# A change to a kernel

A Trainium2 kernel in raw Bass. Each change is traced through the code before it is run; then its result is given, and at the end why.

## The inputs

From the reference program:

~~~python
D_MODEL = 2048
BATCH = 1
SEQ = 256
DEPTH = 2
DEC_BATCH = 8
DEC_SEQ = 4
PAST_LEN = 2048
PAGE_SIZE = 128
PLE_DIM = 256
CONV_W = 4
CHUNK = 64
EPS = 1e-6
GDN_HEAD = 128
GDN_QK_HEADS = D_MODEL // GDN_HEAD
GDN_V_HEADS = 2 * GDN_QK_HEADS
GDN_REP = GDN_V_HEADS // GDN_QK_HEADS
GDN_QK_W = GDN_QK_HEADS * GDN_HEAD
GDN_V_W = GDN_V_HEADS * GDN_HEAD
GDN_CONV_DIM = 2 * GDN_QK_W + GDN_V_W
GDN_IN = GDN_CONV_DIM + GDN_V_W + 2 * GDN_V_HEADS
SSD_D_INNER = 2 * D_MODEL
SSD_HEAD = 64
SSD_HEADS = SSD_D_INNER // SSD_HEAD
SSD_STATE = 128
SSD_GROUPS = 8
SSD_HPG = SSD_HEADS // SSD_GROUPS
SSD_GN = SSD_GROUPS * SSD_STATE
SSD_CONV_DIM = SSD_D_INNER + 2 * SSD_GN
SSD_IN = SSD_D_INNER + SSD_CONV_DIM + SSD_HEADS
SSD_NORM_GROUP = SSD_D_INNER // SSD_GROUPS
N_GDN_LAYERS = (DEPTH + 1) // 2
N_SSD_LAYERS = DEPTH // 2
kernel_name = "gdn_mamba2_hybrid_decode_step"
~~~

The reference program's inputs, by name, type and shape:

~~~text
x_prompt: float32 [1, 256, 2048]
x_sample: float32 [8, 4, 2048]
state_gdn: float32 [1, 8, 32, 128, 128]
cache_gdn_conv: float32 [1, 8, 3, 8192]
state_ssd: float32 [1, 8, 64, 64, 128]
cache_ssd_conv: float32 [1, 8, 3, 6144]
p_prompt: float32 [2, 1, 256, 256]
p_sample: float32 [2, 8, 4, 256]
norm_w: float32 [2, 2048]
gdn_w_in: float32 [1, 2048, 12352]
gdn_conv_w: float32 [1, 4, 8192]
gdn_A_log: float32 [1, 32]
gdn_dt_bias: float32 [1, 32]
gdn_norm_w: float32 [1, 128]
gdn_w_out: float32 [1, 4096, 2048]
ssd_w_in: float32 [1, 2048, 10304]
ssd_conv_w: float32 [1, 4, 6144]
ssd_conv_b: float32 [1, 6144]
ssd_A_log: float32 [1, 64]
ssd_dt_bias: float32 [1, 64]
ssd_D: float32 [1, 64]
ssd_norm_w: float32 [1, 4096]
ssd_w_out: float32 [1, 4096, 2048]
ple_w_proj: float32 [2, 256, 2048]
ple_w_gate: float32 [2, 2048, 2048]
ple_norm_w: float32 [2, 2048]
final_norm_w: float32 [2048]
~~~

## The kernel

This version passes the check below. Parts that the changes do not touch are left out, as marked.

~~~python
from contextlib import ExitStack
import concourse.bass as bass
from concourse import mybir
F32 = mybir.dt.float32
F32R = mybir.dt.float32r
ALU = mybir.AluOpType
ACT = mybir.ActivationFunctionType
AXIS = mybir.AxisListType
P = 128
D_MODEL = 2048
KT = D_MODEL // P
SEQ = 256
DEC_B, DEC_T = 8, 4
NS = DEC_B * DEC_T
T = SEQ + NS
CH = 128
NC = SEQ // CH
CONV_W = 4
# ... lines 19 to 22 left out
GH = 16
# ... lines 24 to 28 left out
UP, UC, US = PRE, PRE + SEQ, PRE + SEQ + PRE * DEC_B
UW = US + NS
# ... lines 31 to 36 left out
T_GPRO = 0
T_GLOOP = T_GPRO + 6
T_GEND = T_GLOOP + 6 * (GH - 1)
T_O1 = T_GEND + 2
# ... lines 41 to 43 left out
T_SLOOP = T_SPRO + 7
T_SEND = T_SLOOP + 10 * (SG - 1)
# ... lines 46 to 50 left out
N_ROUND, N_REST = N_HALF // 4, N_HALF % 4
C_NORM, C_PLE, C_FINAL, C_GNORM = 0, 32, 64, 80
C_GDT, C_GA, C_SDT, C_SA = 81, 82, 83, 84
C_SND = 85
# ... lines 55 to 61 stand in the diff
K_ROW = 16
K_SEL = 32
K_I8 = 64
# ... lines 65 to 75 left out
class Order:
    def __init__(self, eng, sem):
        self.eng, self.sem, self.base, self.n, self.m, self.per = eng, sem, 0, 0, 0, 0
    def enter(self, m, per):
        assert self.n == 0 or self.per == 0
        self.base, self.n, self.m, self.per = self.base + self.n, 0, m, per
    def leave(self, times):
        assert self.n == self.per, (self.n, self.per)
        self.base, self.n, self.m, self.per = self.base + self.per * times, 0, 0, 0
    def link(self, ins):
        self.n += 1
        ins.then_inc(self.sem, 1)
        self.eng.wait_ge(self.sem, self.m * self.per + (self.base + self.n))
def build(nc, weights, x_in, p_in, prm_in, cst_in, gpack, spack, gstate, sstate,
          y_out, gconv_out, sconv_out, gst_p, gst_s, sst_p, sst_s,
          g_rows, s_rows, h_spill, G_DVE, G_ACT, S_DVE, S_ACT):
    with ExitStack() as ctx:
        def sb(name, shape, dt=F32):
            return ctx.enter_context(nc.sbuf_tensor(name, shape, dt))
        def sem(name):
            return ctx.enter_context(nc.semaphore(name))
# ... lines 97 to 108 left out
        psj = [ctx.enter_context(nc.psum_tensor(f"psj{i}", [P, 512], F32)) for i in range(2)]
        psA, psB, psC, psD, psE, psF = (
            ctx.enter_context(nc.psum_tensor(f"ps{c}", [P, 512], F32)) for c in "ABCDEF")
        def carve(sizes):
            out, at = {}, 0
            for name, n in sizes:
                out[name] = arena[:, at:at + n]
                at += n
            assert at <= ARENA, at
            return out
        ident, ones = cst[:, K_ID, :], cst[:, K_ONE, :]
        bmask = cst[0:NS, K_BM, 0:DEC_B]
# ... lines 121 to 129 stand in the diff
                    ("QKS", 2 * NS)])
        gU = ga["U"].rearrange("p (i u) -> p i u", i=4)
        gCR = ga["CR"].rearrange("p (i t) -> p i t", i=4)
        gKN = ga["KN"].rearrange("p (i t) -> p i t", i=2)
# ... lines 134 to 140 stand in the diff
        gco = ga["co"].rearrange("p (i c) -> p i c", i=4)
        gcc = ga["cc"].rearrange("p (k c j) -> p k c j", k=4, c=NC)
        gEG = ga["EG"].rearrange("p (j c) -> p j c", j=2)
        gscc = ga["scc"].rearrange("p (k j) -> p k j", k=5)
        gINS, gSTS = ga["MS"][0:NS, 0:NS], ga["MS"][0:NS, NS:2 * NS]
        gDT = ga["DT"][:, 0:512].rearrange("p (u t) -> p u t", u=4)
        gDTS = ga["DT"][:, 512:512 + 2 * NS].rearrange("p (j t) -> p j t", j=2)
        gAT, gP, gQK, gVB, gVN, gVND = (
            ga[n].rearrange("p (u t) -> p u t", u=4) for n in ("AT", "PP", "QK", "VB", "VN", "VND"))
        gTS = ga["TS"][0:NS, :]
        gATS, gNS, gAS, gBS, gQKS = (
# ... lines 152 to 162 left out
        gVNS, gVNDS = hf[0:NS, 2816:3072], hf[:, 3072:3328]
# ... lines 164 to 209 left out
        took_act = sem("took_act")
# ... lines 211 to 216 left out
        def S(name):
            if name not in sems:
                sems[name] = sem(name)
            return sems[name]
# ... lines 221 to 258 left out
        def _(pe):
            def project(m, per, t0, e, fresh=None):
                hc = 2 * t0 + e // 4
                if e % 4 == 0:
                    pe.wait_ge(wl_ready, m * (2 * per) + (hc + 1))
# ... lines 264 to 273 left out
            def col_sum(out, rhs, start=True, stop=True):
                return pe.matmul(out, ones, rhs, start=start, stop=stop)
# ... lines 276 to 281 left out
            def norm_sum(n):
                for kt in range(KT):
                    pe.wait_ge(S("hsq"), n + kt + 1)
                    mm = col_sum(psA[:, 0:T], dSQ[:, kt % 2, :], start=(kt == 0), stop=(kt == KT - 1))
# ... lines 286 to 303 stand in the diff
                        pe.matmul(psC[:, c * CH:(c + 1) * CH], k_c, k_c, start=True, stop=True)
                        pe.matmul(psC[:, 256 + c * CH:256 + (c + 1) * CH], k_c, q_c, start=True, stop=True)
                    pe.matmul(psE[0:NS, 0:2 * NS], gKN[:, 1, SEQ:T], gKN[:, 0:2, SEQ:T], start=True, stop=True) \
                        .then_inc(S("g_tok"), 1)
                if e == 5:
                    pe.wait_ge(S("g_e1"), m + 1)
                    for c in range(NC):
                        for j in range(2):
# ... lines 312 to 325 stand in the diff
                        mm = halves(psC, slice(u * 64, (u + 1) * 64), gAT[:, u, :], half(gDE[:, 0], lv, 0)[:, u])
                    mm.then_inc(S("g_p"), 1)
                def inv_q(lv):
# ... lines 329 to 333 left out
                    for u in range(4):
                        mm = halves(psE, slice(u * 64, (u + 1) * 64), gP[:, u, :], half(gDE[:, 1], lv, 1)[:, u])
                    mm.then_inc(S("g_qe"), 1)
                for lv in range(6):
                    if e == 7 + 2 * lv:
# ... lines 339 to 350 stand in the diff
                    mm.then_inc(S("g_sample_pe"), 1)
                if e == 18:
# ... lines 353 to 361 left out
                    mm.then_inc(S("g_sample_pe"), 1)
# ... lines 363 to 380 left out
                if e == 22:
# ... lines 382 to 385 left out
                    mm.then_inc(S("g_sample_pe"), 1)
                if e == 23:
                    pe.wait_ge(S("g_vnd"), m * 2 + 1)
                    pe.matmul(psE[:, 0:2 * P], gKT[:, 0, :], ga["VND"][:, 0:2 * P], start=True, stop=True) \
                        .then_inc(S("g_s"), 1)
                    for j in range(2):
                        pe.matmul(psF[:, j * P:(j + 1) * P], gQK[:, j, :], gVN[:, j, :], start=True, stop=True)
                if e == 25:
                    pe.wait_ge(S("g_s1"), m + 1)
                    pe.matmul(psC[:, 2 * P:4 * P], gKN[:, 1, CH:2 * CH], ga["S1"], start=True, stop=True) \
                        .then_inc(S("g_ks"), 1)
                if e == 26:
                    for j in range(2):
                        mm = pe.matmul(psD[NS:2 * NS, 256 + j * P:256 + (j + 1) * P], gQKS[:, j, :],
                                       gVNS[:, j * P:(j + 1) * P], start=True, stop=True)
                    mm.then_inc(S("g_sample_pe"), 1)
# ... lines 402 to 407 stand in the diff
                        .then_inc(S("g_s"), 1)
                    for j in range(2):
                        o = psF[:, (2 + j) * P:(3 + j) * P]
                        pe.matmul(o, gQD[:, j, :], gS1[:, j, :], start=True, stop=False)
                        mm = pe.matmul(o, gQK[:, 2 + j, :], gVN[:, 2 + j, :], start=False, stop=True)
# ... lines 413 to 418 stand in the diff
                            rows = slice(NS * g, NS * g + NS)
# ... lines 420 to 427 stand in the diff
                            pe.transpose(psE[:, at:at + CH], gON[:, 2 * c + j, :], ident)
                    for j in range(2):
# ... lines 430 to 438 stand in the diff
            for k in range(6):
                if k >= 2:
                    bank_wait_act(0, 0, T_GPRO + k, T_GPRO, TA_G)
                for e in range(8):
# ... lines 443 to 448 stand in the diff
                    src = HRG[0:GV, (7, 6, 4, 5)[n], c * CH:(c + 1) * CH]
                    at = (n * NC + c) * GV
                    mm = pe.transpose(psD[:, at:at + GV], src, ident[0:GV, 0:GV])
# ... lines 452 to 457 left out
            with pe.Fori(0, GH - 1) as m:
                for e in range(48):
                    if e % 8 == 0:
                        bank_wait_act(m, 6, T_GLOOP + e // 8, T_GPRO, TA_G)
# ... lines 462 to 464 left out
            for e in range(48):
                k = e // 8
                if e % 8 == 0:
                    if k < 4:
                        bank_wait_act(0, 0, T_GEND + k, T_GPRO, TA_G)
# ... lines 470 to 497 left out
            def ple(tp, te, xp, xe, td, ta, hs, es, hq):
# ... lines 499 to 520 left out
                col_sum(psB[:, 0:T], dSQ[:, (KT - 1) % 2, :], start=False, stop=True).then_inc(S("ess"), 1)
                def add_sum(i, k):
                    pe.wait_ge(S("hsq"), i * 2 + (hq + k - 1))
                    col_sum(psA[:, 0:T], dSQ[:, k, :], start=False, stop=False).then_inc(S("hss"), 1)
# ... lines 525 to 528 left out
                for k in range(2, 4):
                    pe.wait_ge(took_act, ta + k - 1)
# ... lines 531 to 533 left out
                    col_sum(psA[:, 0:T], dSQ[:, k % 2, :], start=(k == 2), stop=False).then_inc(S("hss"), 1)
                with pe.Fori(2, KT // 2) as i:
                    for k in range(2):
                        pe.wait_ge(took_act, i * 2 + (ta + k - 1))
# ... lines 538 to 540 left out
                for k in range(2):
                    pe.wait_ge(S("hsq"), hq + 15 + k)
                    col_sum(psA[:, 0:T], dSQ[:, k, :], start=False, stop=(k == 1)).then_inc(S("hss"), 1)
            out_proj(T_O1, X0["ob1"], TD_O1, 4)
            ple(T_P1, T_E1, X0["p1"], X0["e1"], TD_P1, TA_E1, 16, 0, 16)
            def ssd_mix(m, e):
                if e == 21:
                    pe.wait_ge(S("s_cv"), m + 1)
                    pe.wait_ge(S("s_yd"), m + 1)
                    for c in range(NC):
                        pe.transpose(psA[:, c * P:(c + 1) * P], sCV[:, 0, c * CH:(c + 1) * CH], ident)
                        bank = (psB, psC)[c]
# ... lines 553 to 645 left out
        def _(act):
            ao = Order(act, act_order)
            def upper(m, per, hc):
                act.wait_ge(w_in[hc % 4], m * (4 * per) + 16 * (hc // 4 + 1))
                if hc >= 4:
                    act.wait_ge(half_done, m * per + (hc - 3))
                act.activation(wh[:, hc % 4], ring[:, hc % 4], ACT.Copy).then_inc(wh_ready, 1)
            def ahead(m, per, t):
                upper(m, 2 * per, 2 * t)
                upper(m, 2 * per, 2 * t + 1)
            def tile_wait(m, per, t):
                act.wait_ge(half_done, m * (2 * per) + 2 * t + 2)
            def split_x(src, n, t0):
                if t0:
                    act.wait_ge(half_done, 2 * t0)
                for kt in range(n):
                    act.activation(xh[:, kt, :], src(kt), ACT.Copy).then_inc(xh_ready, 1)
            def normed_x(base, t0, t_next):
# ... lines 664 to 668 left out
                for kt in range(KT):
# ... lines 670 to 672 left out
                    act.activation(xh[:, kt, :], dTM[:, kt % 2, :], ACT.Copy).then_inc(xh_ready, 1)
            def softplus_rows(n, dtc, ac, tile_t, pre, took):
                tile_wait(0, 0, tile_t)
                act.activation(HRG[0:n, 0, :], psj[tile_t % 2][0:n, 0:T], ACT.Identity,
                               bias=prm[0:n, dtc:dtc + 1]).then_inc(took_act, 1)
                ahead(0, 0, tile_t + 2)
                act.wait_ge(took_act, took + 1)
                ao.link(act.activation(HRG[0:n, 1, :], HRG[0:n, 0, :], ACT.Abs))
                act.activation(small[0:n, 2:3], prm[0:n, ac:ac + 1], ACT.Exp)
                act.activation(HRG[0:n, 1, :], HRG[0:n, 1, :], ACT.Exp, scale=-1.0).then_inc(S(pre + "exp"), 1)
# ... lines 683 to 691 left out
            act.dma_start(gpc[:, 0, :], gpack[0, 0]).then_inc(S("g_pq_in"), 16)
# ... lines 693 to 701 left out
            def take_u(i, U):
                return lambda bank: (act.activation(U[:, i, UP:UC], bank[:, 0:SEQ], ACT.Copy),
                                     act.activation(U[:, i, US:UW], bank[:, SEQ:T], ACT.Copy))[1]
            def g_load_rows(m):
                act.dma_start(ga["R"], g_rows[m].partition_broadcast(P)).then_inc(S("g_r_in"), 16)
# ... lines 707 to 710 left out
            def g_decays(m):
                act.wait_ge(S("g_dtx"), m + 1)
                act.wait_ge(S("g_r_in"), m * 16 + 16)
                for c in range(NC):
                    for j in range(2):
                        act.activation(gDT[:, 2 * c + j, :], gR[:, j, 0, c * CH:(c + 1) * CH], ACT.Relu,
                                       bias=gcc[:, 1, c, j:j + 1], scale=-1.0)
                for j in range(2):
                    ins = act.activation(gDTS[:, j, :], gR[:, j, 0, SEQ:T], ACT.Relu, bias=gscc[:, 1, j:j + 1],
                                         scale=-1.0)
                ao.link(ins)
                act.activation(ga["DT"], ga["DT"], ACT.Exp, scale=-1.0).then_inc(S("g_dte"), 1)
            def g_load_qk(m):
                act.dma_start(gpc[:, 0, :], gpack[m, 0]).then_inc(S("g_pq_in"), 16)
            def g_qk_silu(m):
                act.wait_ge(S("g_convq"), m + 1)
                act.dma_start(gconv_out[m, 0], gco[:, 0:2, :]).then_inc(S("g_cq_out"), 16)
# ... lines 728 to 739 stand in the diff
                ahead(0, 0, k + 2)
            take(0, 0)
            take(1, 1)
            softplus_rows(GV, C_GDT, C_GA, 2, "g_", TA_G + 2)
            g_qk_silu(0)
            softplus_log(GV, "g_")
# ... lines 746 to 752 stand in the diff
                .then_inc(S("g_rows_out"), 16)
            take(4, 2)
# ... lines 755 to 762 left out
            act.activation(ga["sc"], psD[:, 256:256 + 5 * GV], ACT.Copy).then_inc(S("g_ccolc"), 1)
            g_decays(0)
            def gdn_body(m, full):
                per = 6 if full else 0
                zt = T_GLOOP + 2 if full else T_GEND
# ... lines 768 to 800 stand in the diff
                    g_load_v(m + 1)
# ... lines 802 to 808 stand in the diff
                        u = 2 * c + j
                        act.activation(gVB[:, u, :], psB[:, u * P:(u + 1) * P], ACT.Copy,
                                       scale=gcc[:, 0, c, j:j + 1])
                for j in range(2):
# ... lines 813 to 818 stand in the diff
                def values(c):
                    act.wait_ge(S("g_vn"), m * 2 + c + 1)
                    act.activation(gVN[:, 2 * c:2 * c + 2, :], psC[:, 0:2 * P].rearrange("p (j t) -> p j t", j=2),
                                   ACT.Copy)
                    for j in range(2):
# ... lines 824 to 850 stand in the diff
                act.activation(gSQO[:, 0:4, :], psF[:, :].rearrange("p (u t) -> p u t", u=4), ACT.Square) \
# ... lines 852 to 884 stand in the diff
            ao.leave(GH - 1)
            gdn_body(GH - 1, False)
# ... lines 887 to 894 left out
            def ple(tp, te, es, hq, hbase, td, end):
# ... lines 896 to 908 left out
                def gate(i, k):
                    act.wait_ge(half_done, i * 4 + 2 * (te + k) + 2)
                    act.wait_ge(S("hnew"), i * 2 + (hq - 16 + k - 1)) if hq - 16 + k - 1 > 0 else None
                    act.activation(dSG[:, k % 2, :], psj[(te + k) % 2][:, 0:T], ACT.Sigmoid).then_inc(took_act, 1)
# ... lines 913 to 941 left out
            act.wait_ge(S("g_y"), GH + 1)
# ... lines 943 to 973 left out
            for k in range(1, 7):
                tile_wait(0, 0, T_SPRO + k)
                take_u(k - 1, sU)(psj[(T_SPRO + k) % 2]).then_inc(took_act, 1)
                ahead(0, 0, T_SPRO + k + 2)
                if k == 3:
# ... lines 979 to 982 left out
                    act.dma_start(sr[:, T + 160:T + 192], HRG[0:SH, 4, SEQ:T]).then_inc(S("s_rows_out"), 16)
# ... lines 984 to 989 left out
                if k == 5:
                    act.wait_ge(S("s_ccol"), 1)
                    act.activation(ccol[:, 0:384], psA[:, 0:384], ACT.Copy).then_inc(S("s_ccolc"), 1)
            def ssd_body(m, full):
                per, t0 = (10, T_SLOOP) if full else (0, T_SEND)
# ... lines 995 to 997 left out
                def took(k):
                    tile_wait(mt, per, t0 + k)
                    bank = psj[(t0 + k) % 2]
# ... lines 1001 to 1007 left out
                def decays(c):
                    for hh in range(HPG):
                        ins = act.activation(sDT[:, hh, :], sR2[:, hh, c * CH:(c + 1) * CH], ACT.Relu,
                                             bias=scc[:, 1, c, hh:hh + 1], scale=-1.0)
# ... lines 1012 to 1061 left out
                act.activation(sTMr, psE[:, 0:T], ACT.Sqrt, bias=eps_c, scale=1.0 / (SX * P)).then_inc(S("s_root"), 1)
# ... lines 1063 to 1081 left out
            act.activation(dRS, psA[:, 0:T], ACT.Sqrt, bias=eps_c, scale=1.0 / D_MODEL).then_inc(S("n_root"), 1)
# ... lines 1083 to 1087 left out
        def _(dve):
# ... lines 1089 to 1114 left out
            def gate_rows(n, pre):
# ... lines 1116 to 1118 left out
                dve.tensor_scalar(H[:, 4, :], H[:, 2, :], -1.0, None, ALU.add).then_inc(S(pre + "w1"), 1)
# ... lines 1120 to 1154 left out
            def conv_tap(U, CV, n, tap, cache, co, j):
                if j == 0:
                    do.link(dve.tensor_copy(U[:, :, UC:US], cache))
                    dve.tensor_copy(co[:, :, 0:PRE], U[:, :, UC - PRE:UC])
                    dve.tensor_copy(co[:, :, PRE:CW], U[:, :, UW - PRE * DEC_B:UW])
                for i in range(n):
                    for dst, a, w in (((0, SEQ), j, SEQ), ((SEQ, T), UC + DEC_B * j, NS)):
                        out, src = CV[:, i, dst[0]:dst[1]], U[:, i, a:a + w]
                        if j == 0:
                            ins = dve.tensor_scalar(out, src, tap(i, j), None, ALU.mult)
                        else:
                            ins = dve.scalar_tensor_tensor(out, src, tap(i, j), out, ALU.mult, ALU.add)
                return ins
# ... lines 1168 to 1173 left out
            def gdn_qk_conv(m, took):
                dve.wait_ge(S("g_pq_in"), m * 16 + 16)
                dve.wait_ge(took_act, took)
# ... lines 1177 to 1187 stand in the diff
                dve.tensor_copy(Y[:, k, :], psj[(t0 + k) % 2][:, 0:T]).then_inc(took_dve, 1)
            def columns(m):
                dve.tensor_copy(
                    gcc.rearrange("p k c j -> p (k c) j"),
                    ccol[:, 0:8 * GV].rearrange("p (k h) -> p k h", h=GV)[:, :, bass.ds(m * 2, 2)])
                dve.tensor_copy(gscc[:, :, :], ga["sc"].rearrange("p (k h) -> p k h", h=GV)[:, :, bass.ds(m * 2, 2)]) \
# ... lines 1194 to 1200 stand in the diff
                dve.tensor_copy(gEG[:, :, DEC_B:DEC_B + 1], gR[:, :, 2, SEQ - 1:SEQ])
                dve.tensor_tensor(gDT[:, :, :], gDT[:, :, :], bc(cst[:, K_INC, :], 1, 4), ALU.mult)
# ... lines 1203 to 1208 stand in the diff
                do.link(dve.tensor_tensor(u4(gAT[:, :, :]), u4(gAT[:, :, :]), kk, ALU.mult))
# ... lines 1210 to 1216 stand in the diff
                dve.tensor_tensor(gNS[:, :, :], bc(ident[0:NS, 0:NS], 1, 2), gATS[:, :, :], ALU.subtract) \
                    .then_inc(S("g_as"), 1)
                dve.tensor_tensor(gQD[:, :, :], bc(gKN[:, 0, CH:2 * CH], 1, 2), gR[:, :, 2, CH:2 * CH], ALU.mult) \
# ... lines 1220 to 1237 left out
                def less_q(lv):
                    if lv < 5:
                        dve.wait_ge(S("g_qd"), m * 5 + lv + 1)
                        D = half(gDE[:, 0], lv, 0)
                        dve.tensor_tensor(D, D, packed(psA[:, 0:2 * P], lv), ALU.subtract).then_inc(S("g_dd"), 1)
                    dve.wait_ge(S("g_qe"), m * 6 + lv + 1)
                    E = half(gDE[:, 1], lv, 1)
                    dve.scalar_tensor_tensor(E, packed(psE[:, 0:2 * P], lv), cst[:, K_BM, K_ROW + lv:K_ROW + lv + 1],
                                             E, ALU.mult, ALU.add).then_inc(S("g_de"), 1)
                dve.wait_ge(S("g_pv_in"), m * 16 + 16)
                dve.wait_ge(S("g_e1"), m + 1)
                for lv in range(6):
# ... lines 1250 to 1256 stand in the diff
                            .then_inc(S("g_bs"), 1)
                    if lv == 4:
                        dve.wait_ge(S("g_sample_pe"), m * 6 + SMP_PE["esp"])
                        dve.tensor_copy(gES[:, :, :, :],
                                        bc(psD[0:NS, 320:320 + 2 * NS].rearrange("p (j t) -> p j t", j=2), 2, 4)) \
                            .then_inc(S("g_es"), 1)
                    if lv == 4:
# ... lines 1264 to 1269 stand in the diff
                for j in range(2):
# ... lines 1271 to 1276 stand in the diff
                dve.wait_ge(S("g_ks"), m + 1)
                for j in range(2):
                    ins = dve.scalar_tensor_tensor(gVB[:, 2 + j, :], psC[:, (2 + j) * P:(3 + j) * P], gcc[:, 2, 1, j:j + 1],
                                                   gVB[:, 2 + j, :], ALU.mult, ALU.add)
                ins.then_inc(S("g_rhs"), 1)
                dve.wait_ge(S("g_sample_pe"), m * 6 + SMP_PE["osm"])
                dve.wait_ge(S("g_sample_act"), m * 4 + SMP_ACT["qs"])
# ... lines 1284 to 1291 stand in the diff
                                                   psE[:, j * P:(j + 1) * P], ALU.mult, ALU.add)
                ins.then_inc(S("g_s2"), 1)
                if not full:
                    take_out(T_O1, 1)
                def states(g):
                    bank = (psA, psB, psC, psD)[g]
                    for r in range(2):
                        b = 4 * r + g
                        for j in range(2):
                            at = r * 256 + j * P
                            ins = dve.scalar_tensor_tensor(gS[:, b, j, :], gS[:, b, j, :],
                                                           gEG[:, j, b:b + 1],
# ... lines 1304 to 1312 stand in the diff
                do.link(dve.reciprocal(ga["OR"], ga["OR"]))
                dve.tensor_tensor(gON[:, 0:4, :], psF[:, :].rearrange("p (u t) -> p u t", u=4),
# ... lines 1315 to 1322 stand in the diff
                                         prm[:, C_GNORM:C_GNORM + 1], gZS[:, :, 0:SEQ], ALU.mult, ALU.mult)
                dve.scalar_tensor_tensor(Y[:, bass.ds(m * 2, 2), SEQ:T],
# ... lines 1325 to 1338 stand in the diff
            do.link(dve.tensor_tensor(gSTS, gINS, ident[0:NS, 0:NS], ALU.subtract))
            gdn_qk_conv(0, 2)
            gate_rows(GV, "g_")
            dve.wait_ge(S("g_eg"), 1)
            dve.wait_ge(took_act, 4)
# ... lines 1344 to 1352 stand in the diff
                gdn_body(m, True)
                dve.wait_ge(took_act, m * 6 + 12)
            do.leave(GH - 1)
            gdn_body(GH - 1, False)
            def out_proj(t0, xb, td, back, first):
                with dve.Fori(first // 2, KT // 2) as i:
                    for k in range(2):
                        dve.wait_ge(half_done, i * 4 + 2 * (t0 + k) + 2)
                        dve.tensor_copy(Y[:, i * 2 + k, :], psj[(t0 + k) % 2][:, 0:T]).then_inc(took_dve, 1)
# ... lines 1362 to 1373 left out
            def ple(tp, te, xp, xe, td, layer, hq):
                lower_x(lambda kt: dp[:, kt, :], PLE_K, xp)
                for i in range(KT):
# ... lines 1377 to 1380 left out
                    dve.tensor_copy(eb[:, i, :], psj[(tp + i) % 2][:, 0:T]).then_inc(took_dve, 1)
# ... lines 1382 to 1389 left out
                with dve.Fori(0, KT // 2) as i:
                    do.enter(i, 2)
                    for k in range(2):
                        dve.wait_ge(took_act, i * 2 + ((TA_E1, TA_E2)[layer] + k + 1))
# ... lines 1394 to 1406 left out
            def ssd_body(m, took0, last=False):
                dve.wait_ge(S("s_yd"), m + 1)
                dve.wait_ge(S("s_pc_in"), m * 16 + 16)
                dve.wait_ge(took_act, took0)
# ... lines 1411 to 1443 left out
                dve.tensor_tensor(sCB[:, :, :], psD[:, 0:2 * P].rearrange("p (c t) -> p c t", c=NC),
                                  bc(cst[:, K_INC, :], 1, NC), ALU.mult).then_inc(S("s_cb"), 1)
# ... lines 1446 to 1603 left out
    for lv in range(6):
# ... lines 1605 to 1663 left out
~~~

## The check

Each version is built for the chip and then run in the instruction-level simulator with its race detector on. The run must end, and the outputs must be finite and agree with the reference within bounds. A version can fail by a data race, a semaphore race, a deadlock, NaN or inf, wrong values, a read of memory that it has not written, or a refusal by the build. The simulator fills memory that was never written with NaN and refuses most reads of bytes that still belong to an earlier tile. The race detector takes semaphore waits and drains, with what follows from them, as order. Queue order serves between TensorE's matmuls and transposes, except in the row-tile case below; on another engine it does not order a compute instruction's write after an earlier compute instruction's read, whatever the distance. It also counts as data races, when nothing orders them, two engines on one PSUM bank and 32-partition quadrant, reads included; two matmuls from different row tiles of one tiling mode into one bank and quadrant; and two Pool instructions in which different Q7 cores both read or both write the same 16 partitions, the cores being counted from each operand's start partition. A wait on an engine's compute instruction covers its earlier compute instructions. Most reads of SBUF or PSUM bytes last written under another tensor's name are refused, padding included.

## Change 1, to the kernel above

~~~diff
--- before.py
+++ after.py
@@ -55,7 +55,7 @@
 N_PRM = C_SND + 2 * SX * SG
 SMP_PE = {n: i + 1 for i, n in enumerate(("ast", "sqs", "esp", "smp", "us", "osm"))}
 SMP_ACT = {n: i + 1 for i, n in enumerate(("asc", "kmc", "qs", "vnds"))}
-G_DVE_LINKS, S_DVE_LINKS = 17, 27
+G_DVE_LINKS, S_DVE_LINKS = 15, 27
 ARENA = 15900
 K_ID, K_ONE, K_INC, K_M1, K_LEV = 0, 1, 2, 3, 4
 K_BM = 10
@@ -121,9 +121,9 @@
         tok_sel = cst[:, K_BM, K_SEL:K_SEL + NS]
         seq_mask = cst[:, K_BM, K_I8:K_I8 + DEC_B * DEC_B].rearrange("p (b c) -> p b c", b=DEC_B)
         eps_c = small[:, 0:1]
-        ga = carve([("U", 4 * UW), ("CR", 4 * T), ("KN", 2 * T), ("R", 2 * 3 * T), ("SQ", 2 * T), ("RS", 2 * T),
+        ga = carve([("U", 4 * UW), ("CR", 4 * T), ("KN", 2 * T), ("R", 2 * 3 * T), ("SQ", 2 * T),
                     ("pc", PC_G), ("co", 4 * CW), ("cc", 16), ("sc", 5 * GV), ("scc", 10), ("EG", 18), ("MS", 2 * NS),
-                    ("SQO", 6 * P), ("ON", 6 * P), ("OS", 6), ("OR", 6),
+                    ("SQO", 6 * P), ("ON", 6 * P), ("OS", 12), ("OR", 12),
                     ("DT", 512 + 2 * NS), ("AT", 512), ("DE", 1024), ("PP", 512), ("QK", 512), ("VB", 512),
                     ("VN", 512), ("VND", 512), ("KTK", 256), ("S1", 256), ("S2", 256), ("QD", 256),
                     ("ZS", 2 * T), ("TS", NS), ("ATS", 2 * NS), ("NS", 2 * NS), ("AS", 2 * NS), ("BS", 2 * NS),
@@ -134,7 +134,6 @@
         gR = ga["R"].rearrange("p (j k t) -> p j k t", j=2, k=3)
         gSQ = ga["SQ"].rearrange("p (i t) -> p i t", i=2)
         gSQO, gON = (ga[n].rearrange("p (u t) -> p u t", u=6) for n in ("SQO", "ON"))
-        gRS = ga["RS"].rearrange("p (i t) -> p i t", i=2)
         gpc = ga["pc"].rearrange("p (h c) -> p h c", h=2)
         gpc_cache = [gpc[:, n, 0:48].rearrange("p (i c) -> p i c", i=2) for n in range(2)]
         gpc_tap = [gpc[:, n, 48:56].rearrange("p (i c) -> p i c", i=2) for n in range(2)]
@@ -286,18 +285,34 @@
                     mm.then_inc(S("hss"), 1)
             def gdn_norm(m):
                 pe.wait_ge(S("g_sq"), m + 1)
-                col_sum(psA[:, 0:T], gSQ[:, 0, :])
-                col_sum(psB[:, 0:T], gSQ[:, 1, :]).then_inc(S("g_ss"), 1)
+                for n in range(2):
+                    for c in range(NC):
+                        pe.matmul(psB[:, 2 * n + c:2 * n + c + 1], gSQ[:, n, c * CH:(c + 1) * CH], ones[:, 0:1],
+                                  start=True, stop=True)
+                for n in range(2):
+                    mm = pe.matmul(psB[0:NS, 4 + n:5 + n], gSQ[:, n, SEQ:T], ones[:, 0:1], start=True, stop=True)
+                mm.then_inc(S("g_ss"), 1)
+            def gdn_scale():
+                for n, bank in ((1, psE), (0, psF)):
+                    for c in range(NC):
+                        r = ga["OR"][:, 6 + 2 * n + c:7 + 2 * n + c].to_broadcast([P, P])
+                        pe.matmul(bank[:, c * CH:(c + 1) * CH], r, ident, start=True, stop=True)
+                    r = ga["OR"][0:NS, 10 + n:11 + n].to_broadcast([NS, P])
+                    mm = pe.matmul(bank[:, SEQ:T], r, ident[0:NS, 0:NS], start=True, stop=True)
+                mm.then_inc(S("g_rb"), 1)
             def gdn_ready(m, e):
-                if e == 6:
+                if e == 8:
                     pe.wait_ge(S("g_as"), m + 1)
-                if e == 12:
+                if e == 10:
+                    pe.wait_ge(S("g_sample_act"), m * 4 + SMP_ACT["asc"])
+                if e == 14:
                     pe.wait_ge(S("g_bs"), m + 1)
                 if e == 26:
                     pe.wait_ge(S("g_sample_act"), m * 4 + SMP_ACT["vnds"])
             def gdn_mix(m, e, more):
                 if e == 0:
                     pe.wait_ge(S("g_kn"), m + 1)
+                    pe.wait_ge(S("g_y"), m + 1)
                     for c in range(NC):
                         k_c, q_c = (gKN[:, n, c * CH:(c + 1) * CH] for n in (1, 0))
                         pe.transpose(psA[:, c * P:(c + 1) * P], k_c, ident)
@@ -312,14 +327,14 @@
                             mm = pe.transpose(psB[:, (2 * c + j) * P:(2 * c + j + 1) * P], gDE[:, 1, 2 * c + j, :],
                                               ident)
                     mm.then_inc(S("g_dt"), 1)
-                if e == 6:
+                if e == 8:
                     for j in range(2):
-                        mm = pe.transpose(psE[0:NS, 64 + NS * j:64 + NS * (j + 1)], gATS[:, j, :], ident[0:NS, 0:NS])
+                        mm = pe.transpose(psD[0:NS, 384 + NS * j:384 + NS * (j + 1)], gATS[:, j, :], ident[0:NS, 0:NS])
                     mm.then_inc(S("g_sample_pe"), 1)
                 def inv_p(lv):
                     if lv == 0:
                         pe.wait_ge(S("g_d"), m + 1)
-                        pe.wait_ge(S("g_sample_act"), m * 4 + SMP_ACT["asc"])
+                        pe.wait_ge(S("g_qkd"), m + 1)
                     else:
                         pe.wait_ge(S("g_dd"), m * 5 + lv)
                     for u in range(4):
@@ -339,12 +354,12 @@
                         inv_p(lv)
                     if e == 8 + 2 * lv:
                         inv_q(lv)
-                if e == 7:
+                if e == 10:
                     for j in range(2):
                         mm = pe.matmul(psD[0:NS, 256 + NS * j:256 + NS * (j + 1)], gATS[:, j, :], gAS[:, j, :],
                                        start=True, stop=True)
                     mm.then_inc(S("g_sample_pe"), 1)
-                if e == 12:
+                if e == 14:
                     for j in range(2):
                         mm = pe.matmul(psD[0:NS, 320 + NS * j:320 + NS * (j + 1)], gBS[:, j, :], gNS[:, j, :],
                                        start=True, stop=True)
@@ -402,6 +417,8 @@
                 if e == 27:
                     pe.wait_ge(S("g_rhs"), m + 1)
                     new_values(1)
+                if e == 28 and more:
+                    gdn_norm(m + 1)
                 if e == 29:
                     pe.wait_ge(S("g_vnd"), m * 2 + 2)
                     pe.matmul(psE[:, 0:2 * P], gKT[:, 1, :], ga["VND"][:, 2 * P:4 * P], start=True, stop=True) \
@@ -413,6 +430,8 @@
                     mm.then_inc(S("g_o"), 1)
                 if e == 30:
                     pe.wait_ge(S("g_sample_act"), m * 4 + SMP_ACT["kmc"])
+                    if more:
+                        pe.wait_ge(S("g_nc"), m + 2)
                     pe.wait_ge(S("g_ot"), m + 1)
                     for r in range(2):
                         for g in range(4):
@@ -420,8 +439,13 @@
                             mm = pe.matmul((psA, psB, psC, psD)[g][:, r * 256:(r + 1) * 256], gKM[rows, r, :],
                                            gVNDS[rows, :], start=True, stop=True)
                     mm.then_inc(S("g_sp"), 1)
-                if e == 37:
+                if e == 37 and more:
                     pe.wait_ge(S("g_on"), m + 1)
+                    gdn_scale()
+                if e == 41:
+                    pe.wait_ge(S("g_on"), m + 1)
+                    if more:
+                        pe.wait_ge(S("g_kn"), m + 2)
                     for j in range(2):
                         for c in range(NC):
                             at = j * SEQ + c * CH
@@ -430,9 +454,6 @@
                         mm = pe.matmul(psF[:, NS * j:NS * (j + 1)], gON[NS:2 * NS, 4 + j, :],
                                        ident[NS:2 * NS, NS:2 * NS], start=True, stop=True)
                     mm.then_inc(S("g_ont"), 1)
-                if e == 40 and more:
-                    pe.wait_ge(S("g_su"), m * 4 + 2)
-                    gdn_norm(m + 1)
             def bank_wait_act(m, per, t0, phase_t, took0):
                 pe.wait_ge(took_act, m * per + (took0 + t0 - phase_t - 1))
             norm_sum(0)
@@ -443,6 +464,9 @@
                     project(0, 0, T_GPRO + k, e, fresh=X0["g"] if k == 0 else None)
                 if k == 3:
                     gdn_norm(0)
+                if k == 5:
+                    pe.wait_ge(S("g_rc"), 1)
+                    gdn_scale()
             pe.wait_ge(S("g_hrows"), 1)
             for n in range(4):
                 for c in range(NC):
@@ -728,12 +752,11 @@
                 act.activation(gCR[:, 0:2, :], gCR[:, 0:2, :], ACT.Silu).then_inc(S("g_qk"), 1)
                 act.wait_ge(S("g_qk"), m + 1)
                 act.activation(gSQ[:, :, :], gCR[:, 0:2, :], ACT.Square).then_inc(S("g_sq"), 1)
-            def g_qk_roots(m):
+            def g_qk_sums(m):
                 act.wait_ge(S("g_ss"), m + 1)
-                g_roots(gRS, psA, psB, 1.0).then_inc(S("g_rs"), 1)
-            def g_roots(dst, bank0, bank1, scale):
-                act.activation(dst[:, 1, :], bank1[:, 0:T], ACT.Sqrt, bias=eps_c, scale=scale)
-                return act.activation(dst[:, 0, :], bank0[:, 0:T], ACT.Sqrt, bias=eps_c, scale=scale)
+                act.activation(ga["OS"][:, 6:10], psB[:, 0:4], ACT.Copy, scale=float(P))
+                act.activation(ga["OS"][0:NS, 10:12], psB[0:NS, 4:6], ACT.Copy, scale=float(P)) \
+                    .then_inc(S("g_nc"), 1)
             def take(k, i):
                 tile_wait(0, 0, k)
                 take_u(i, gU)(psj[k % 2]).then_inc(took_act, 1)
@@ -746,7 +769,10 @@
             tile_wait(0, 0, 3)
             act.activation(HRG[0:GV, 7, :], psj[1][0:GV, 0:T], ACT.Sigmoid).then_inc(took_act, 1)
             ahead(0, 0, 5)
-            g_qk_roots(0)
+            g_qk_sums(0)
+            act.wait_ge(S("g_nc"), 1)
+            act.activation(ga["OR"][:, 6:12], ga["OS"][:, 6:12], ACT.Sqrt, bias=eps_c, scale=1.0 / P) \
+                .then_inc(S("g_rs"), 1)
             decay_rows(GV, "g_")
             act.wait_ge(S("g_hrows"), 1)
             act.dma_start(g_rows.rearrange("m (j c) -> (m j) c", j=2), HRG[0:GV, 6:9, :]) \
@@ -768,33 +794,36 @@
                 def take_z(j):
                     tile_wait(m if full else 0, per, zt + j)
                     act.activation(gZS[:, j, :], psj[(zt + j) % 2][:, 0:T], ACT.Silu).then_inc(took_act, 1)
+                def up(n):
+                    upper(m if full else 0, 2 * per, 2 * (T_GLOOP if full else T_GEND) + n)
                 if full:
                     act.wait_ge(S("g_cq_out"), m * 16 + 16)
                     g_load_qk(m + 1)
                 act.wait_ge(S("g_tok"), m + 1)
                 act.activation(ga["KTK"], psA[:, 0:2 * P], ACT.Copy)
+                up(4)
                 act.wait_ge(S("g_dt"), m + 1)
                 act.activation(gDE[:, 0], psB[:, :].rearrange("p (u t) -> p u t", u=4), ACT.Copy) \
                     .then_inc(S("g_d"), 1)
+                if full:
+                    tile_wait(m, per, T_GLOOP)
+                    take_u(0, gU)(psj[T_GLOOP % 2]).then_inc(took_act, 1)
+                else:
+                    take_z(0)
+                up(5)
                 act.wait_ge(S("g_sample_pe"), m * 6 + SMP_PE["ast"])
-                act.activation(gAS[:, :, :], psE[0:NS, 64:64 + 2 * NS].rearrange("p (j t) -> p j t", j=2), ACT.Copy) \
+                act.activation(gAS[:, :, :], psD[0:NS, 384:384 + 2 * NS].rearrange("p (j t) -> p j t", j=2), ACT.Copy) \
                     .then_inc(S("g_sample_act"), 1)
                 if full:
                     act.wait_ge(S("g_rf"), m + 1)
                     g_load_rows(m + 1)
-                if full:
-                    tile_wait(m, per, T_GLOOP)
-                    take_u(0, gU)(psj[T_GLOOP % 2]).then_inc(took_act, 1)
-                    ahead(m, per, T_GLOOP + 2)
-                else:
-                    take_z(0)
-                    ahead(0, 0, T_O1)
+                up(6)
                 if full:
                     tile_wait(m, per, T_GLOOP + 1)
                     take_u(1, gU)(psj[(T_GLOOP + 1) % 2]).then_inc(took_act, 1)
-                    ahead(m, per, T_GLOOP + 3)
                 else:
                     take_z(1)
+                up(7)
                 act.wait_ge(S("g_convv"), m + 1)
                 act.dma_start(gconv_out[m, 1], gco[:, 2:4, :]).then_inc(S("g_cv_out"), 16)
                 if full:
@@ -802,7 +831,6 @@
                 act.activation(gCR[:, 2:4, :], gCR[:, 2:4, :], ACT.Silu).then_inc(S("g_cv"), 1)
                 if not full:
                     split_x(lambda kt: Y[:, kt, :], KT, T_O1)
-                    ahead(0, 0, T_O1 + 1)
                 act.wait_ge(S("g_tokv"), m + 1)
                 for c in range(NC):
                     for j in range(2):
@@ -813,6 +841,7 @@
                     ins = act.activation(gVBS[:, j, :], psF[0:NS, j * P:(j + 1) * P], ACT.Copy,
                                          scale=gscc[0:NS, 0, j:j + 1])
                 ins.then_inc(S("g_vb"), 1)
+                up(8)
                 act.wait_ge(S("g_sample_pe"), m * 6 + SMP_PE["smp"])
                 act.activation(gKM[:, :, :], psD[:, 256:512].rearrange("p (r d) -> p r d", r=2), ACT.Copy) \
                     .then_inc(S("g_sample_act"), 1)
@@ -824,27 +853,28 @@
                         ins = act.activation(gVND[:, 2 * c + j, :], psC[:, j * P:(j + 1) * P], ACT.Copy,
                                              scale=gcc[:, 3, c, j:j + 1])
                     ins.then_inc(S("g_vnd"), 1)
-                values(0)
-                if full:
-                    take_z(0)
-                    ahead(m, per, T_GLOOP + 4)
-                else:
-                    ahead(0, 0, T_O1 + 2)
-                act.wait_ge(S("g_s"), m * 2 + 1)
-                act.activation(ga["S1"], psE[:, 0:2 * P], ACT.Copy).then_inc(S("g_s1"), 1)
                 for j in range(2):
                     ins = act.activation(gOT[:, j, :], psD[NS:2 * NS, j * P:(j + 1) * P], ACT.Copy,
                                          scale=gscc[NS:2 * NS, 3, j:j + 1])
                 ins.then_inc(S("g_sample_act"), 1)
+                values(0)
                 act.wait_ge(S("g_sample_pe"), m * 6 + SMP_PE["us"])
                 act.activation(gVNS, psA[0:NS, 0:2 * P], ACT.Copy)
                 for j in range(2):
                     ins = act.activation(gVNDS[:, j * P:(j + 1) * P], psA[:, j * P:(j + 1) * P], ACT.Copy,
                                          scale=gscc[:, 4, j:j + 1])
                 ins.then_inc(S("g_sample_act"), 1)
+                if full:
+                    take_z(0)
+                act.wait_ge(S("g_s"), m * 2 + 1)
+                act.activation(ga["S1"], psE[:, 0:2 * P], ACT.Copy).then_inc(S("g_s1"), 1)
+                up(9)
+                if full:
+                    g_qk_silu(m + 1)
                 values(1)
-                if not full:
-                    ahead(0, 0, T_O1 + 3)
+                if full:
+                    g_qk_sums(m + 1)
+                up(10)
                 act.wait_ge(S("g_o"), m + 1)
                 act.wait_ge(S("g_ot"), m + 1)
                 act.activation(gSQO[NS:2 * NS, 4:6, :], gOT[:, :, :], ACT.Square)
@@ -852,33 +882,31 @@
                     .then_inc(S("g_osq"), 1)
                 if full:
                     take_z(1)
-                    ahead(m, per, T_GLOOP + 5)
-                    g_qk_silu(m + 1)
                 act.wait_ge(S("g_oss"), m + 1)
+                if full:
+                    act.wait_ge(S("g_nc"), m + 2)
                 act.activation(ga["OR"], ga["OS"], ACT.Sqrt, bias=eps_c, scale=1.0 / P).then_inc(S("g_rs2"), 1)
-                if not full:
-                    ahead(0, 0, T_O1 + 4)
-                else:
-                    g_qk_roots(m + 1)
+                up(11)
                 act.wait_ge(S("g_s2"), m + 1)
                 act.dma_start(gst_p[m], ga["S2"]).then_inc(S("g_sp_out"), 16)
                 act.wait_ge(S("g_su"), m * 4 + 4)
                 act.dma_start(gst_s[m], hf[:, 0:2048]).then_inc(S("g_st_out"), 16)
-                if full:
+                up(12)
+                if full:
+                    g_decays(m + 1)
                     tile_wait(m, per, T_GLOOP + 4)
                     take_u(2, gU)(psj[T_GLOOP % 2]).then_inc(took_act, 1)
-                    ahead(m, per, T_GLOOP + 6)
-                if full:
-                    g_decays(m + 1)
+                up(13)
                 act.wait_ge(S("g_y"), m + 2)
                 act.wait_ge(S("g_st_out"), m * 16 + 16)
                 act.wait_ge(S("g_sp_out"), m * 16 + 16)
                 act.wait_ge(S("g_cv_out"), m * 16 + 16)
                 if full:
                     g_load_states(m + 1)
+                    up(14)
                     tile_wait(m, per, T_GLOOP + 5)
                     take_u(3, gU)(psj[(T_GLOOP + 5) % 2]).then_inc(took_act, 1)
-                    ahead(m, per, T_GLOOP + 7)
+                    up(15)
             with act.Fori(0, GH - 1) as m:
                 ao.enter(m, G_ACT)
                 gdn_body(m, True)
@@ -1177,11 +1205,9 @@
                 conv(gU[:, 0:2, :], gCR[:, 0:2, :], 2, lambda i, j: gpc_tap[0][:, i, j:j + 1], gpc_cache[0],
                      gco[:, 0:2, :], S("g_convq"))
             def gdn_qk_norm(m):
-                dve.wait_ge(S("g_rs"), m + 1)
-                do.link(dve.reciprocal(gRS[:, 1, :], gRS[:, 1, :]))
-                dve.tensor_tensor(gKN[:, 1, :], gCR[:, 1, :], gRS[:, 1, :], ALU.mult)
-                do.link(dve.reciprocal(gRS[:, 0, :], gRS[:, 0, :]))
-                dve.scalar_tensor_tensor(gKN[:, 0, :], gCR[:, 0, :], float(P) ** -0.5, gRS[:, 0, :],
+                dve.wait_ge(S("g_rb"), m + 1)
+                dve.tensor_tensor(gKN[:, 1, :], gCR[:, 1, :], psE[:, 0:T], ALU.mult)
+                dve.scalar_tensor_tensor(gKN[:, 0, :], gCR[:, 0, :], float(P) ** -0.5, psF[:, 0:T],
                                          ALU.mult, ALU.mult).then_inc(S("g_kn"), 1)
             def take_out(t0, k):
                 dve.wait_ge(half_done, 2 * (t0 + k) + 2)
@@ -1194,7 +1220,7 @@
                     .then_inc(S("g_dtx"), 1)
             def u4(ap):
                 return ap.rearrange("p (c j) t -> p c j t", c=NC)
-            def gdn_body(m, full):
+            def gdn_prepare(m):
                 beta = gR[:, :, 1, 0:SEQ].rearrange("p j (c t) -> p c j t", c=NC)
                 dve.wait_ge(S("g_dte"), m + 1)
                 dve.tensor_copy(gEG[:, :, 0:DEC_B], gR[:, :, 2, T - DEC_B:T])
@@ -1203,6 +1229,7 @@
                 do.link(dve.tensor_tensor(gDTS[0:NS], gDTS[0:NS], bc(gINS, 1, 2), ALU.mult))
                 dve.tensor_tensor(gATS[:, :, :], gDTS[0:NS], gR[0:NS, :, 1, SEQ:T], ALU.mult)
                 do.link(dve.tensor_tensor(u4(gAT[:, :, :]), u4(gDT[:, :, :]), beta, ALU.mult))
+            def gdn_body(m, full):
                 dve.wait_ge(S("g_tok"), m + 1)
                 kk = bc(psC[:, 0:256].rearrange("p (c t) -> p c t", c=NC), 2, 2)
                 qk = bc(psC[:, 256:512].rearrange("p (c t) -> p c t", c=NC), 2, 2)
@@ -1210,7 +1237,7 @@
                 do.link(dve.tensor_tensor(gP[:, :, :], gAT[:, :, :], bc(cst[:, K_M1, :], 1, 4), ALU.mult))
                 dve.tensor_tensor(gDE[:, 1], bc(ident, 1, 4), gP[:, :, :], ALU.subtract) \
                     .then_inc(S("g_e1"), 1)
-                dve.tensor_tensor(u4(gQK[:, :, :]), u4(gDT[:, :, :]), qk, ALU.mult)
+                dve.tensor_tensor(u4(gQK[:, :, :]), u4(gDT[:, :, :]), qk, ALU.mult).then_inc(S("g_qkd"), 1)
                 do.link(dve.tensor_tensor(gTS, psE[0:NS, NS:2 * NS], gSTS, ALU.mult))
                 do.link(dve.tensor_tensor(gATS[:, :, :], gATS[:, :, :], bc(gTS, 1, 2), ALU.mult))
                 dve.tensor_tensor(gQKS[:, :, :], gDTS[0:NS], bc(psE[0:NS, 0:NS], 1, 2), ALU.mult)
@@ -1250,7 +1277,7 @@
                     mask_p(lv)
                     if lv < CONV_W:
                         v_tap(lv)
-                    if lv == 1:
+                    if lv == 2:
                         dve.wait_ge(S("g_sample_pe"), m * 6 + SMP_PE["sqs"])
                         dve.tensor_tensor(gBS[:, :, :], bc(ident[0:NS, 0:NS], 1, 2),
                                           psD[0:NS, 256:256 + 2 * NS].rearrange("p (j t) -> p j t", j=2), ALU.add) \
@@ -1264,6 +1291,18 @@
                         if not full:
                             lower_x(lambda kt: Y[:, kt, :], KT, X0["oa1"])
                     less_q(lv)
+                def qk_taps(js):
+                    for j in js:
+                        ins = conv_tap(gU[:, 0:2, :], gCR[:, 0:2, :], 2, lambda i, j: gpc_tap[0][:, i, j:j + 1],
+                                       gpc_cache[0], gco[:, 0:2, :], j)
+                        if j < CONV_W - 1:
+                            do.link(ins)
+                        else:
+                            ins.then_inc(S("g_convq"), 1)
+                if full:
+                    dve.wait_ge(S("g_pq_in"), m * 16 + 32)
+                    dve.wait_ge(took_act, m * 6 + 8)
+                    qk_taps((0, 1))
                 dve.wait_ge(S("g_sample_pe"), m * 6 + SMP_PE["smp"])
                 dve.wait_ge(S("g_vb"), m + 1)
                 dve.wait_ge(S("g_sample_act"), m * 4 + SMP_ACT["kmc"])
@@ -1271,6 +1310,8 @@
                     ins = dve.scalar_tensor_tensor(gVBS[:, j, :], psD[0:NS, j * P:(j + 1) * P], gscc[0:NS, 2, j:j + 1],
                                                    gVBS[:, j, :], ALU.mult, ALU.add)
                 ins.then_inc(S("g_rss"), 1)
+                if full:
+                    qk_taps((2, 3))
                 if not full:
                     dve.wait_ge(xl_ready, X0["oa1"] + KT)
                     take_out(T_O1, 0)
@@ -1284,8 +1325,6 @@
                 dve.tensor_tensor(gOT[:, :, :], gOT[:, :, :],
                                   psD[NS:2 * NS, 256:512].rearrange("p (j e) -> p j e", j=2), ALU.add) \
                     .then_inc(S("g_ot"), 1)
-                if full:
-                    gdn_qk_conv(m + 1, m * 6 + 8)
                 dve.wait_ge(S("g_s"), m * 2 + 2)
                 for j in range(2):
                     ins = dve.scalar_tensor_tensor(gS2[:, j, :], gS1[:, j, :], gEG[:, j, DEC_B:DEC_B + 1],
@@ -1304,9 +1343,10 @@
                                                            bank[:, at:at + P], ALU.mult, ALU.add)
                     ins.then_inc(S("g_su"), 1)
                 dve.wait_ge(S("g_osq"), m + 1)
-                dve.tensor_reduce(ga["OS"], gSQO[:, :, :], AXIS.X, ALU.add).then_inc(S("g_oss"), 1)
+                dve.tensor_reduce(ga["OS"][:, 0:6], gSQO[:, :, :], AXIS.X, ALU.add).then_inc(S("g_oss"), 1)
                 dve.wait_ge(S("g_sp"), m + 1)
-                states(0)
+                for g in range(3):
+                    states(g)
                 if full:
                     columns(m + 1)
                 dve.wait_ge(S("g_rs2"), m + 1)
@@ -1315,8 +1355,10 @@
                                   bc(ga["OR"][:, 0:4], 2, P), ALU.mult)
                 dve.tensor_tensor(gON[NS:2 * NS, 4:6, :], gOT[:, :, :], bc(ga["OR"][NS:2 * NS, 4:6], 2, P), ALU.mult) \
                     .then_inc(S("g_on"), 1)
-                states(1)
-                if not full:
+                states(3)
+                if full:
+                    gdn_qk_norm(m + 1)
+                else:
                     take_out(T_O1, 2)
                 dve.wait_ge(S("g_ont"), m + 1)
                 dve.scalar_tensor_tensor(Y[:, bass.ds(m * 2, 2), 0:SEQ], psE[:, :].rearrange("p (j t) -> p j t", j=2),
@@ -1325,14 +1367,13 @@
                                          psF[:, 0:2 * NS].rearrange("p (j t) -> p j t", j=2),
                                          prm[:, C_GNORM:C_GNORM + 1], gZS[:, :, SEQ:T], ALU.mult, ALU.mult) \
                     .then_inc(S("g_y"), 1)
-                states(2)
-                states(3)
-                if full:
-                    gdn_qk_norm(m + 1)
+                if full:
+                    gdn_prepare(m + 1)
                 else:
                     take_out(T_O1, 3)
             do.link(dve.memset(gU[:, :, 0:PRE], 0.0))
             do.link(dve.memset(gSQO[:, 4:6, :], 0.0))
+            do.link(dve.memset(ga["OS"], 0.0))
             do.link(dve.tensor_tensor(gINS.rearrange("p (t b) -> p t b", b=DEC_B),
                                       cst[0:NS, K_INC, 0:NS].rearrange("p (t b) -> p t b", b=DEC_B),
                                       bc(bmask, 1, DEC_T), ALU.mult))
@@ -1344,9 +1385,12 @@
             dve.scalar_tensor_tensor(HRG[0:GV, 4, :], HRG[0:GV, 7, :], -1.0, HRG[0:GV, 8, :],
                                      ALU.mult, ALU.mult).then_inc(S("g_hrows"), 1)
             dve.memset(small[:, 5:6], 0.0).then_inc(S("g_y"), 1)
+            dve.wait_ge(S("g_rs"), 1)
+            dve.reciprocal(ga["OR"][:, 6:12], ga["OR"][:, 6:12]).then_inc(S("g_rc"), 1)
             gdn_qk_norm(0)
             dve.wait_ge(S("g_ccolc"), 1)
             columns(0)
+            gdn_prepare(0)
             dve.wait_ge(took_act, 6)
             with dve.Fori(0, GH - 1) as m:
                 do.enter(m, G_DVE)
~~~

### Trace

1. Hunks in order.
   - G_DVE_LINKS goes 17→15.
   - Arena: RS is dropped, OS and OR become 12 wide.
   - `gdn_norm` writes column sums to psB[:, 0:6]. New `gdn_scale` writes psE/psF[:, 0:T] and raises g_rb.
   - Readiness waits move to e=8, 10 and 14. e=0 gains the g_y wait.
   - The gATS transpose moves to psD[0:NS, 384:448] at e=8. inv_p(0) waits g_qkd instead of asc.
   - sqs moves to e=10, esp to e=14, norm to e=28, scale to e=37, output transposes to e=41. e=30 gains g_nc.
   - ACT: `g_qk_sums`, prologue Sqrt, `up(4..15)`, moved takes, gOT copy, silu and decays.
   - DVE: norm reads PSUM, `gdn_prepare` is split off, taps are split, g_bs is at lv 2, states run 0–2 then 3, OS memset, g_rc.

2. Link count for one full DVE body. Prepare gives 2 (gDTS, gAT). The printed start gives 4 (gAT, gP, gTS, gATS). The v taps, if built as the qk taps are, give 4. The qk taps give 1 inside plus 3 outside, so 4. The OR reciprocal gives 1. Total 15, and the old count had two RS reciprocals more. This agrees with `assert self.n == self.per`.

3. Mathematics of the norm. psB column 2n+c is the sum over k of SQ[k, c*128+m], scaled by P into OS[:, 6+2n+c]. Sqrt with scale 1/P and eps restores sqrt(ss+eps). In `gdn_scale` lhsT is OR broadcast along columns and rhs is ident, so out[m,n]=OR[n]. K (n=1) is in psE, Q in psF, and `gdn_qk_norm` multiplies gCR[1] by psE and gCR[0] by psF. The indices match. Each DVE op has a single PSUM input, and outputs of 288 fp32 fit one bank.

4. Are all OS bytes written before the 12-column reads? OS[NS:, 10:12] is never written by ACT. `do.link(dve.memset(ga["OS"], 0.0))` precedes g_convq, which ACT waits for before writing OS. Rows beyond NS give sqrt(eps), which is finite and whose reciprocal is unused. Columns 0:6 come from the reduce before g_oss.

5. psC at e=7. DVE still reads qk from psC while inv_p(0) would write it. g_as is now awaited only at e=8, but g_qkd sits on the gQK op and inv_p(0) waits m+1. psE at e=8: DVE's gTS and gQKS reads precede the g_as op, and `gdn_ready` holds e=8. psA at inv_q(0): ACT's KTK read precedes g_d.

6. psD at e=8, 10 and 14. The earlier states(3) read is covered by g_y ≥ m+1 at e=0. ACT's asc copy is awaited at e=10, and DVE's read at lv 2 is awaited through g_bs at e=14. Can DVE reach g_bs? It needs g_p of level 2 (e=11) and sqs (e=10), both before e=14. At lv 4 it needs esp (e=14). No cycle.

7. psB at e=28. ACT's gVB reads come before g_qk_silu(m+1) on ACT, whose g_sq is awaited. ACT reads psB in `g_qk_sums(m+1)` and raises g_nc to m+2 (first body: 1→2). PE waits m+2 at e=30 before the g=1 state matmuls write psB. Next body: g_y ≥ m+1 follows states(3), so the removed g_su wait is replaced.

8. psE/psF at e=37. The last readers are DVE's gS2 (psE), ACT's Square (psF, through g_osq) and DVE's gON (psF), and all lie behind g_on m+1. OR[:, 6:12] is inverted by the linked reciprocal before g_on. g_rb counts 1 in the prologue and m+2 in body m, as `gdn_qk_norm(m+1)` waits. PE then waits g_kn m+2 at e=41 before overwriting.

9. Row tiles in psF: scale's sample matmul uses K=32 at partitions 0–31, while the e=41 matmul uses partitions 32–63 into the same bank. The Trainium skill's PSUM page says different row tiles may not write one bank at once. Here g_rb is on scale's final psF matmul, DVE waits for it, and PE waits for g_kn. They are ordered. The next scale comes after g_y.

10. gKN is overwritten earlier. PE's printed reads (e=0, 25) are before e=37 and covered by g_rb. DVE's own gQD read of gKN is covered through PE's later use of gQD.

11. `gdn_prepare(m+1)` overwrites gEG right after states(3) read it on the same engine. Does anything order this? g_kn follows states(3), PE waits g_kn at e=41, and DVE waits g_ont before prepare. Yes. gDT: ACT's g_decays waits g_dtx from columns(m+1), behind DVE's gDT reads, and prepare waits g_dte m+2. gAT and gATS readers on PE end by e=17. gR for m+1 is awaited by g_decays through g_r_in.

12. Split taps: took_act m*6+8 is 6 prologue takes plus u0 and u1. g_pq_in m*16+32 is load m+2. The new gco write follows g_cq_out, since ACT waits it before issuing that load. `g_convq` is once per body.

13. Weight halves. Full body: up(4..15), 12 halves, as six `ahead` calls gave. Last body: up(4..13), the same as five. up(n) needs half n−4 done, i.e. e=4(n−4)+3. up(6) needs e=11, past the asc wait that ACT already satisfied. up(9) needs e=23. up(10) needs e=27. PE needs up(10) at e=40 and up(11) at e=44, and both precede ACT's g_s2 wait. up(12) to up(15) serve the next body.

14. Crossing waits. e=28 needs g_sq, so ACT silu needs g_convq, so DVE taps (2,3), after g_rss. None needs e≥28. ACT `values(1)` comes before `g_qk_sums`, so g_vnd reaches e=29. e=37 needs g_on, so ACT g_rs2, which follows g_nc. ACT's g_decays needs columns, placed before DVE's g_rs2 wait. e=41 needs g_kn, which needs only e=37 and g_sp. Closed.

15. Prologue. PE after k=5 waits g_rc. DVE needs g_eg and g_hrows first, from ACT's decay_rows, which needs tiles up to 3. `ahead(0, 0, 5)` already supplied tile 5. No cycle.

16. The gOT copy now precedes values(0). ACT waited smp just before; sample_act order stays asc, kmc, qs, vnds. The matmul writing psD[NS:2NS, 0:256] is in left-out lines. DVE reads the neighbouring quadrant after the same smp wait, and different quadrants may be read together.

17. No fault is found. The riskiest access is `gdn_scale` and the e=41 matmul sharing psF, closed by `pe.wait_ge(S("g_kn"), m + 2)`. Remaining doubt lies in left-out PE lines between e=18 and e=22. The forecast is a pass.

Verdict before the run: it passes the check (chance of passing: 77 in 100).

### Result

The version passed the check. It also gave the right result on a Trainium2 chip.

## Why change 1 passed

A near version failed with a data race:

~~~text
PsumBankConflict: PSUM bank conflict (core 0): PE WRITE(psC) and the earlier DVE READ(psC) both use PSUM bank 4, partitions 0-31, and nothing orders them: the earlier instruction is DVE instruction #98 and engine PE is only synchronized with DVE instructions through #97.
Prior Instruction I-7105 : DVE TensorTensor out=[dt.float32@arena_set+9964:[[15900, 128], [1, 512]]] in=[dt.float32@arena_set+7340:[[15900, 128], [1, 512]], dt.float32@psC_set+256:[[512, 128], [128, 2], [0, 2], [1, 128]]] op=AluOpType.mult 
[cut]
~~~

From that version to this one:

~~~diff
--- before.py
+++ after.py
@@ -55,5 +55,5 @@
 N_PRM = C_SND + 2 * SX * SG
 SMP_PE = {n: i + 1 for i, n in enumerate(("ast", "sqs", "esp", "smp", "us", "osm"))}
-SMP_ACT = {n: i + 1 for i, n in enumerate(("asc", "kmc", "vnds", "qs"))}
+SMP_ACT = {n: i + 1 for i, n in enumerate(("asc", "kmc", "qs", "vnds"))}
 G_DVE_LINKS, S_DVE_LINKS = 15, 27
 ARENA = 15900
@@ -335,4 +335,5 @@
                     if lv == 0:
                         pe.wait_ge(S("g_d"), m + 1)
+                        pe.wait_ge(S("g_qkd"), m + 1)
                     else:
                         pe.wait_ge(S("g_dd"), m * 5 + lv)
@@ -853,4 +854,8 @@
                                              scale=gcc[:, 3, c, j:j + 1])
                     ins.then_inc(S("g_vnd"), 1)
+                for j in range(2):
+                    ins = act.activation(gOT[:, j, :], psD[NS:2 * NS, j * P:(j + 1) * P], ACT.Copy,
+                                         scale=gscc[NS:2 * NS, 3, j:j + 1])
+                ins.then_inc(S("g_sample_act"), 1)
                 values(0)
                 act.wait_ge(S("g_sample_pe"), m * 6 + SMP_PE["us"])
@@ -864,8 +869,4 @@
                 act.wait_ge(S("g_s"), m * 2 + 1)
                 act.activation(ga["S1"], psE[:, 0:2 * P], ACT.Copy).then_inc(S("g_s1"), 1)
-                for j in range(2):
-                    ins = act.activation(gOT[:, j, :], psD[NS:2 * NS, j * P:(j + 1) * P], ACT.Copy,
-                                         scale=gscc[NS:2 * NS, 3, j:j + 1])
-                ins.then_inc(S("g_sample_act"), 1)
                 up(9)
                 if full:
@@ -1237,5 +1238,5 @@
                 dve.tensor_tensor(gDE[:, 1], bc(ident, 1, 4), gP[:, :, :], ALU.subtract) \
                     .then_inc(S("g_e1"), 1)
-                dve.tensor_tensor(u4(gQK[:, :, :]), u4(gDT[:, :, :]), qk, ALU.mult)
+                dve.tensor_tensor(u4(gQK[:, :, :]), u4(gDT[:, :, :]), qk, ALU.mult).then_inc(S("g_qkd"), 1)
                 do.link(dve.tensor_tensor(gTS, psE[0:NS, NS:2 * NS], gSTS, ALU.mult))
                 do.link(dve.tensor_tensor(gATS[:, :, :], gATS[:, :, :], bc(gTS, 1, 2), ALU.mult))
~~~

The place most easily broken is `psC` at e=7. At e=0 PE writes the k·k products to columns 0–255 and the q·k products to 256–511. DVE reads the latter in `dve.tensor_tensor(u4(gQK[:, :, :]), u4(gDT[:, :, :]), qk, ALU.mult)`. PE's `inv_p(0)` then rewrites `psC`.

Before the change, the e=6 `g_as` wait stood in front; `g_as` is raised by a later DVE instruction, so it covered the gQK read. The change moves that wait to e=8, one step too late. What holds now is `pe.wait_ge(S("g_qkd"), m + 1)` in `inv_p(0)`, with the increment on the gQK multiply.

The near version lacks both lines. Its message names that multiply: a DVE read at `psC_set+256` with a zero-step head dimension, DVE #98, with PE synchronized only through #97. #97 is likely the `g_e1` subtraction just before it, which PE awaits at e=5. `g_d` comes from ACT and did not order PE behind #98.

The deciding rule is the check's and the PSUM page's: two engines on one bank and quadrant need an order. The near diff also moves the `gOT` copy and swaps two `SMP_ACT` names consistently; the message does not involve them, but the new order also puts ACT's `psD` read under the `vnds` wait that PE makes at e=26 before it writes that bank and quadrant. The near version on a chip: not run.

The trace in hindsight. Step 5 decided it: it asked whether `inv_p(0)` at e=7 could overwrite `psC` under the gQK read, and closed that with `g_qkd`.

Step 15 is false in "DVE needs g_eg and g_hrows first": DVE waits for `g_eg` and `took_act` 4, and itself raises `g_hrows`, which ACT and PE await. The conclusion of no cycle stands.

Step 2 assumed the four v-tap links, step 16 left a `psD` writer unseen, and step 17 left doubt over PE lines between e=18 and e=22. The pass settles these for the simulator, and the chip run gave the right result. Step 17 named `psF` as the riskiest access; the near run shows `psC` was the place that broke.

To carry over. When a wait moves to a later step, list every instruction its semaphore covered, bystander PSUM reads by another engine included, and check that each bank's next write between the old and new positions still waits for those reads.
